# A change to a kernel

A Trainium2 kernel in Tile. Each change is traced through the code before it is run; then its result is given, and at the end why.

## The inputs

From the reference program:

~~~python
D_MODEL = 2048
BATCH = 1
SEQ = 256
DEPTH = 2
S5_WIDTH = D_MODEL
S5_GROUP = 16
S5_GROUPS = S5_WIDTH // S5_GROUP
S5_STATE = 64
S5_DT_MIN = 1e-3
S5_DT_MAX = 1e-1
ATT_HEADS = 16
ATT_HEAD_DIM = D_MODEL // ATT_HEADS
Q_LORA = 512
KV_LORA = 512
IDX_HEADS = 16
IDX_DIM = 128
IDX_TOPK = 256
Q_BLOCK = 128
DSA_IN_WIDTH = Q_LORA + KV_LORA + IDX_DIM + IDX_HEADS
REL_BUCKETS = 32
REL_MAX_DIST = 128
MOE_GROUPS = 4
MOE_PER_GROUP = 8
MOE_EXPERTS = MOE_GROUPS * MOE_PER_GROUP
MOE_TOPK = 2
MOE_FF = 256
DN_ALPHA = (2 * DEPTH) ** 0.25
DN_BETA = (8 * DEPTH) ** -0.25
N_S5_LAYERS = (DEPTH + 1) // 2
N_DSA_LAYERS = DEPTH // 2
LN_EPS = 1e-5
RMS_EPS = 1e-6
kernel_name = "hybrid_s5_dsa_hmoe_deepnorm"
~~~

The reference program's inputs, by name, type and shape:

~~~text
x: float32 [1, 256, 2048]
rel_bias: float32 [32, 16]
s5_w_in: float32 [1, 2048, 2048]
s5_a_re: float32 [1, 128, 64]
s5_a_im: float32 [1, 128, 64]
s5_log_dt: float32 [1, 128]
s5_b_re: float32 [1, 128, 64, 16]
s5_b_im: float32 [1, 128, 64, 16]
s5_c_re: float32 [1, 128, 16, 64]
s5_c_im: float32 [1, 128, 16, 64]
s5_d: float32 [1, 128, 16]
s5_w_glu: float32 [1, 2048, 2048]
s5_w_out: float32 [1, 2048, 2048]
dsa_w_in: float32 [1, 2048, 1168]
dsa_q_norm: float32 [1, 512]
dsa_kv_norm: float32 [1, 512]
dsa_w_uq: float32 [1, 512, 2048]
dsa_w_qidx: float32 [1, 512, 2048]
dsa_w_uk: float32 [1, 16, 128, 512]
dsa_w_uv: float32 [1, 16, 512, 128]
dsa_w_out: float32 [1, 2048, 2048]
moe_w_group: float32 [2, 2048, 4]
moe_b_group: float32 [2, 4]
moe_w_expert: float32 [2, 2048, 32]
moe_b_expert: float32 [2, 32]
moe_w_gate: float32 [2, 32, 2048, 256]
moe_w_up: float32 [2, 32, 2048, 256]
moe_w_down: float32 [2, 32, 256, 2048]
ln_mix_g: float32 [2, 2048]
ln_mix_b: float32 [2, 2048]
ln_ffn_g: float32 [2, 2048]
ln_ffn_b: float32 [2, 2048]
~~~

## The kernel

This version passes the check below. Parts that the changes do not touch are left out, as marked.

~~~python
import itertools
import math
from contextlib import ExitStack
import concourse.bass as bass
import concourse.tile as tile
from concourse import mybir
from concourse.bass import ds
from concourse._compat import with_exitstack
F32 = mybir.dt.float32
F32R = mybir.dt.float32r
BF16 = mybir.dt.bfloat16
I32 = mybir.dt.int32
AF = mybir.ActivationFunctionType
OP = mybir.AluOpType
AX = mybir.AxisListType
D = 2048
L = 256
P = 128
KC = D // P
CB = 512
NBLK = D // CB
GP = 16
NST = 64
NPAIR = 64
ALPHA = 4.0 ** 0.25
MAGIC = 1.5 * 2.0 ** 23
# ... lines 27 to 32 stand in the diff
TOPK = 64
NEXP = 32
CAP = 32
WCAP = 64
NQ = NEXP // 4
FF = 256
# ... lines 39 to 43 left out
def dram(ap, offset, dims):
    return bass.AP(tensor=ap.tensor, offset=ap.offset + offset, ap=dims)
@with_exitstack
def kernel_body(ctx: ExitStack, tc: tile.TileContext, A, out):
    nc = tc.nc
    V, S, G, T = nc.vector, nc.scalar, nc.gpsimd, nc.tensor
    const = ctx.enter_context(tc.tile_pool(name="const", bufs=1))
    ringp = ctx.enter_context(tc.tile_pool(name="ring", bufs=RING))
    accp = ctx.enter_context(tc.tile_pool(name="accp", bufs=1, reuse_waits="tile"))
    def mm(o, l, r, start, stop):
        T.matmul(o, l, r, start=start, stop=stop)
    def keep_warm(p, n):
        for _ in range(n):
            mm(p[:, 0:P], ident, ident, True, True)
# ... lines 58 to 61 left out
    def parts(src, dst):
        S.activation(dst[0], src, AF.Copy)
        V.tensor_tensor(dst[1], src, dst[0].bitcast(F32), op=OP.subtract)
# ... lines 65 to 72 left out
    def new_acc():
        accs.append(accp.tile([P, 2, D], F32, name="acc", tag="acc"))
    plan = []
    issued = []
    spare, spare_pool, last_spare = set(), [None], {}
    def issue():
        i = len(issued)
        if i < len(plan):
            t = (spare_pool[0] if i in spare else ringp).tile([P, 4096], F32, name="ring", tag="ring")
            plan[i](t)
            issued.append(t)
    taken = [0]
    def take():
        t = issued[taken[0]]
        taken[0] += 1
        return t
    def col_block(w, cols, rows_p, rows_c):
        def f(t):
            nc.sync.dma_start(t.rearrange("p (c n) -> p c n", c=KC),
                              dram(w, cols, [[rows_p, P], [rows_c, KC], [1, CB // 2]]))
        return f
    between = []
    def w_in_first(t):
        for k in range(2):
            nc.sync.dma_start(t.rearrange("p (c n) -> p c n", c=KC)[:, 8 * k:8 * k + 8],
                              dram(A["s5_w_in"], k * 8 * D, [[KC * D, P], [D, 8], [1, CB // 2]]))
            while between:
                between.pop(0)()
    def w_in_blk(b):
        return col_block(A["s5_w_in"], b * 256, KC * D, D)
    def w_glu_blk(b):
        return col_block(A["s5_w_glu"], b * 256, D, P * D)
    def out_blk(w, b, h):
        def f(t):
            nc.sync.dma_start(t.rearrange("p (c n) -> p c n", c=8),
                              dram(w, h * 8 * P * D + b * CB, [[D, P], [P * D, 8], [1, CB]]))
        return f
    def gb(g, b, i):
        def f(t):
            nc.sync.dma_start(t[:, 0:D], dram(A[g], i * D, [[0, P], [1, D]]))
            nc.sync.dma_start(t[:, D:2 * D], dram(A[b], i * D, [[0, P], [1, D]]))
        return f
# ... lines 115 to 125 stand in the diff
                plan.append(out_blk(A["s5_w_out"], b, h))
        plan.append(gb("ln_mix_g", "ln_mix_b", 0))
    accs = []
    class _Acc:
        def __getitem__(self, k):
            return accs[-1][k]
    acc = _Acc()
    ident = const.tile([P, P], F32, name="ident")
    def iota_diff(t):
        G.iota(t, pattern=[[1, P]], base=0, channel_multiplier=-1, allow_small_or_imprecise_dtypes=True)
    iota_diff(ident)
    V.tensor_scalar(ident, ident, 0.0, None, op0=OP.is_equal)
    def bucket_runs():
# ... lines 139 to 143 left out
        arr = [int(b[max(255 - i, 0)]) for i in range(384)]
        runs, st = [], 0
        for i in range(1, 385):
            if i == 384 or arr[i] != arr[st]:
                runs.append((st, i, arr[st]))
                st = i
        return runs
    lnp = ctx.enter_context(tc.tile_pool(name="lnp", bufs=1))
    drp = ctx.enter_context(tc.tile_pool(name="dad", bufs=1, space=bass.MemoryType.DRAM))
    scr = drp.tile([HEADS, P, 384], F32, name="scr")
    def bias_rows(relT, arr):
# ... lines 155 to 166 stand in the diff
            for c2 in range(2):
                for h in range(2):
                    T.transpose(p[:, c2 * 256 + h * 128:c2 * 256 + (h + 1) * 128], src[:, h, c + c2::KC], ident)
            S.activation(xT[:, c - c0:c - c0 + 2, :], p.rearrange("p (a b) -> p a b", a=2), AF.Copy)
    def s5():
        with ExitStack() as ph:
            big = ph.enter_context(tc.tile_pool(name="s5big", bufs=2, reuse_waits="tile"))
            late = ExitStack()
            prm = late.enter_context(tc.tile_pool(name="s5p", bufs=1, reuse_waits="tile"))
            prep, pbs = ExitStack(), ExitStack()
            keep = pbs.enter_context(tc.tile_pool(name="s5k", bufs=1, side="right", reuse_waits="tile"))
            ppb = pbs.enter_context(tc.tile_pool(name="s5pb", bufs=1, side="right", space=bass.MemoryType.PSUM, reuse_waits="tile"))
            tmp = prep.enter_context(tc.tile_pool(name="s5t", bufs=1, side="right", reuse_waits="tile"))
            pu = ph.enter_context(tc.tile_pool(name="s5u", bufs=1, space=bass.MemoryType.PSUM, reuse_waits="tile"))
            pro = prep.enter_context(tc.tile_pool(name="s5pro", bufs=3, space=bass.MemoryType.PSUM, reuse_waits="tile"))
            def small(name, shape):
                return tmp.tile(shape, F32, name=name)
            are = small("are", [64, 128]); aim = small("aim", [64, 128]); ldt = small("ldt", [64, 2])
            x = big.tile([P, 2, D], F32, name="x", tag="big")
            nc.sync.dma_start(ldt, dram(A["s5_log_dt"], 0, [[2, 64], [1, 2]]))
# ... lines 187 to 193 stand in the diff
                    nc.sync.dma_start(braw[i], dram(A[n], 0, [[P * GP, 64], [GP, P], [1, GP]]))
            between.append(load_b)
            issue()
            tbp = late.enter_context(tc.tile_pool(name="s5tb", bufs=2, reuse_waits="tile"))
            crp = late.enter_context(tc.tile_pool(name="s5c", bufs=3, reuse_waits="tile"))
            cr = {}
            def st_cr(cb, eng):
                cr[cb] = [crp.tile([P, NST], F32, name=f"cr{i}") for i in range(2)]
                for i, n in enumerate(("s5_c_re", "s5_c_im")):
                    eng.dma_start(cr[cb][i], dram(A[n], cb * P * NST, [[NST, P], [1, NST]]))
            for cb in range(3):
# ... lines 205 to 218 stand in the diff
                k = small(name + "k", [64, n]); f = small(name + "f", [64, n]); q = small(name + "q", [64, n])
                e = keep.tile([64, n], F32, name=name + "e"); s = small(name + "s", [64, n])
                si = tmp.tile([64, n], I32, name=name + "si")
                xc = small(name + "x", [64, n])
                fill = list(fill)
                def nxt():
# ... lines 225 to 230 left out
                V.tensor_scalar(k, k, MAGIC, None, op0=OP.subtract)
# ... lines 232 to 248 left out
                    nxt()
                return e, s
            v64 = lambda t: t.rearrange("p (a b) -> p a b", a=2)
            xr = small("xr", [64, 128]); th = small("th", [64, 128])
            phi = small("phi", [64, 128])
            t1 = small("t1", [64, 128]); t2 = small("t2", [64, 128]); fr = small("fr", [64, 128])
# ... lines 255 to 267 stand in the diff
                    S.activation(tb[cb][1][:, j, :], iot, AF.Identity, scale=PHI[:, pr:pr + 1], bias=cmag)
            def st_f(cb):
                V.scalar_tensor_tensor(fl(tb[cb][0]), fl(tb[cb][1]), MAGIC, fl(tb[cb][0]), op0=OP.subtract, op1=OP.subtract)
            keep_warm(pro.tile([P, 512], F32, name="mm"), W_S5[0])
            dt, _ = expm1_exp("dt", ldt, 2, [])
            V.tensor_scalar(are, are, -1e-4, None, op0=OP.min)
            dtb = dt[:, :, None].to_broadcast([64, 2, 64])
            V.tensor_tensor(v64(xr), v64(are), dtb, op=OP.mult)
            V.tensor_tensor(v64(th), v64(aim), dtb, op=OP.mult)
            def angle():
                V.tensor_tensor(fr, phi, t1, op=OP.subtract)
                S.activation(sn, fr, AF.Sin, scale=TWO_PI)
                S.activation(sh, fr, AF.Sin, scale=PI_LO)
            def to_phi():
# ... lines 282 to 288 stand in the diff
            pus = {}
            def st_u(cb, c0=0, c1=KC):
# ... lines 291 to 299 stand in the diff
                    mm(p[:, 0:L], w[:, c, (cb % 2) * 128:(cb % 2 + 1) * 128], xT[:, c, :], c == 0, c == KC - 1)
                if c1 < KC:
# ... lines 302 to 308 stand in the diff
                transpose_x(x, xT, pro, (2 * k,))
                if 2 <= k < 6:
                    st_u(0, 2 * (k - 2), 2 * (k - 1))
            r, em1 = expm1_exp("r", xr, 128, [
                lambda: V.tensor_scalar(phi, th, 1.0 / (2.0 * math.pi), None, op0=OP.mult),
                lambda: V.tensor_scalar(t1, phi, MAGIC, MAGIC, op0=OP.add, op1=OP.subtract),
                lambda: x_tr(0), lambda: x_tr(1), angle, to_phi, lambda: x_tr(2),
                lambda: V.tensor_tensor(den, are, are, op=OP.mult),
                lambda: V.tensor_tensor(t1, aim, aim, op=OP.mult),
                lambda: V.tensor_tensor(den, den, t1, op=OP.add),
                lambda: V.scalar_tensor_tensor(s2, sh, -2.0, sh, op0=OP.mult, op1=OP.mult)])
            zT = big.tile([P, KC, L], F32, name="zT", tag="big")
            pb = [ppb.tile([P, GP, 64], F32, name=f"pb{i}", bufs=1) for i in range(2)]
            def st_pb(i, g):
                for k in range(8 * g, 8 * g + 8):
                    T.transpose(pb[i][:, k, :], braw[i][:, :, k], ident[0:64, 0:64])
# ... lines 325 to 331 left out
            V.tensor_tensor(ni, r, sn, op=OP.mult)
            V.reciprocal(den, den)
            V.scalar_tensor_tensor(nr, s2, 1.0, em1, op0=OP.add, op1=OP.mult)
            V.tensor_tensor(t1, ni, aim, op=OP.mult)
            V.tensor_tensor(nr, nr, s2, op=OP.add)
            V.tensor_tensor(ki, ni, are, op=OP.mult)
            V.tensor_tensor(kr, nr, are, op=OP.mult)
            V.tensor_tensor(t2, nr, aim, op=OP.mult)
            V.tensor_tensor(kr, kr, t1, op=OP.add)
            V.tensor_tensor(ki, ki, t2, op=OP.subtract)
            V.tensor_tensor(kr, kr, den, op=OP.mult)
# ... lines 343 to 442 stand in the diff
                V.scalar_tensor_tensor(y, uT[cb], DD[:, cb:cb + 1], yp[:, 0:L], op0=OP.mult, op1=OP.add)
                S.activation(y2, y, AF.Square, scale=math.sqrt(0.044715))
            def st_g2(cb):
                y, y2, yp = yy[cb]
                V.scalar_tensor_tensor(y2, y2, 1.0, y, op0=OP.add, op1=OP.mult)
                S.activation(y2, y2, AF.Tanh, scale=SQ2PI)
            def st_g3(cb):
# ... lines 450 to 455 stand in the diff
                             start=(cb == 0 and ob % 2 == 0), stop=cb == KC - 1, skip_group_check=True)
            gx = []
            def st_x(c0, c1):
                if c0 == 0:
                    gx.extend((pu.tile([P, 2, L], F32, name="u"), take().rearrange("p (c n) -> p c n", c=KC)))
                for c in range(c0, c1):
# ... lines 462 to 524 stand in the diff
            st_glu(cb - 1, range(NG))
            st_y(cb); st_g1(cb); st_g2(cb); st_g3(cb)
            st_x(14, 15)
            st_glu(cb, range(NG))
            st_x(15, 16)
            for _ in range(NG // 2 + 1):
                issue()
            sT = [big.tile([P, KC, L], F32R, name="sTr", tag="big")]
            tgs = []
# ... lines 534 to 541 stand in the diff
                S.activation(tg, src, AF.Tanh, scale=0.25)
                V.scalar_tensor_tensor(tg, tg, 1.0, zT[:, ob, :], op0=OP.add, op1=OP.mult)
                tgs.append((ob, tg))
            late.close()
            wk = ph.enter_context(tc.tile_pool(name="s5w2", bufs=1, reuse_waits="tile"))
            spl = ph.enter_context(tc.tile_pool(name="s5sp", bufs=3, reuse_waits="tile"))
# ... lines 548 to 555 stand in the diff
                ws[i] = split(spl, ws["w"][:, (i % 8) * 512:(i % 8 + 1) * 512])
                if i % 8 == 7:
                    issue()
            w_split(0)
            todo = [lambda ob=ob: st_sig(ob, gl[ob // 2][:, ob % 2, :]) for ob in range(NG)]
            todo += [lambda ob=ob: st_sig(NG + ob, gx[0][:, ob, :]) for ob in range(2)]
            for c in range(0, KC, 4):
                parts(fl(zT[:, c:c + 4]), [fl(t[:, c:c + 4]) for t in (zr, zl)])
                if c == 0:
# ... lines 565 to 571 stand in the diff
                    for i, (a, b) in enumerate(((0, 0), (0, 1), (1, 0))):
                        for c2 in range(2):
                            for k in range(2):
                                n = c2 * 256 + k * 128
                                T.matmul(pg[:, k, :], ws[8 * o + c // 2][a][:, n:n + 128], (zr, zl)[b][:, c + c2, :],
                                         start=c + c2 + k + i == 0, stop=c + c2 == KC - 1 and i == 2, skip_group_check=True)
# ... lines 578 to 586 stand in the diff
            return out_proj(lambda c, h: [t[:, c, h * 128:(h + 1) * 128] for t in sT], po, spl, todo)()
    def out_proj(parts_of, pmm, spl, todo=()):
        stt = lnp.tile([P, 2, NBLK, 6], F32, name="ln_st")
        w, ws, po, rest, at = {}, {}, {}, list(todo), [0]
        N = 16 * NBLK
        def w_split(i):
            if i >= N:
                return
            if i % 8 == 0:
                w[0] = take().rearrange("p (c n) -> p c n", c=8)
# ... lines 597 to 599 left out
        def evac(b, h):
            bs = slice(b * CB, (b + 1) * CB)
            p = po[b][h]
            rest.append(lambda: V.scalar_tensor_tensor(acc[:, h, bs], acc[:, h, bs], ALPHA, p, op0=OP.mult, op1=OP.add))
            rest.append(lambda: V.bn_stats(stt[:, h, b, :], acc[:, h, bs]))
# ... lines 605 to 614 left out
                    po[b] = [pmm[b % 2].tile([P, 512], F32, name="mm") for _ in range(2)]
# ... lines 616 to 647 left out
    def ln_start(stt):
        if isinstance(stt, tuple):
            stt, gbt = stt
        else:
            gbt = take()
# ... lines 653 to 657 left out
        return mv, ve, gbt[:, 0:D], gbt[:, D:2 * D]
    def layer_norm(stt):
        mv, ve, g, b = ln_start(stt)
        cut = lambda t, q: t.rearrange("p (k c) -> p k c", c=KC)[:, :, 4 * q:4 * q + 4]
        def centre(q, h):
            V.scalar_tensor_tensor(cut(acc[:, h], q), cut(acc[:, h], q), mv[:, h, 0:1], cut(g, q), op0=OP.subtract, op1=OP.mult)
        rs = newton_rsqrt(ve, 2, [lambda q=q, h=h: centre(q, h) for q in range(2) for h in range(2)])
        def shift(q, h):
            V.scalar_tensor_tensor(cut(acc[:, h], q), cut(acc[:, h], q), rs[:, h:h + 1], cut(b, q), op0=OP.mult, op1=OP.add)
        return centre, shift, rs
    def last_norm(stt):
        with ExitStack() as ph:
            one = ph.enter_context(tc.tile_pool(name="fin", bufs=1, reuse_waits="tile"))
            ps = ph.enter_context(tc.tile_pool(name="finp", bufs=1, space=bass.MemoryType.PSUM, reuse_waits="tile"))
# ... lines 672 to 683 left out
            N = CB
            cs = [slice(c, c + N) for c in range(0, D, N)]
            row = ident[0:1, 0:1].to_broadcast([1, P])
            po = []
            for k, s in enumerate(cs):
                po.append(ps.tile([P, N], F32, name=f"po{k}"))
                mm(po[k], row, b[0:1, s], True, False)
            keep_warm(ps.tile([P, N], F32, name="junk"), W_END)
            def centre(h, s):
                V.scalar_tensor_tensor(acc[:, h, s], acc[:, h, s], mv[:, h, 0:1], g[:, s], op0=OP.subtract, op1=OP.mult)
            def store(h, s):
                nc.sync.dma_start(dram(out, h * P * D + s.start, [[D, P], [1, N]]), acc[:, h, s])
# ... lines 696 to 699 left out
            V.tensor_scalar(dg, ident, y[:, 1:2], None, op0=OP.mult)
            def shift(k):
                s = cs[k]
                V.scalar_tensor_tensor(acc[:, 0, s], acc[:, 0, s], y[:, 0:1], b[:, s], op0=OP.mult, op1=OP.add)
# ... lines 704 to 706 left out
            for k, s in enumerate(cs):
                if k > 1:
                    centre(1, s)
                mm(po[k], dg, acc[:, 1, s], False, True)
                S.activation(acc[:, 1, s], po[k], AF.Copy)
# ... lines 712 to 715 left out
    def gu_part(n, li, e, half):
        def f(t):
            for i in range(2):
                nc.sync.dma_start(t[:, i * D:(i + 1) * D],
                                  dram(A[n], (li * NEXP + e + i) * D * FF + half * 8 * FF, [[KC * FF, P], [1, 8 * FF]]))
        return f
    def dn_cols(li, e, half):
        def f(t):
            for j in range(2):
                nc.sync.dma_start(t[:, j * D:(j + 1) * D].rearrange("p (j n) -> p j n", j=2),
                                  dram(A["moe_w_down"], (li * NEXP + e + j) * FF * D + half * 1024,
                                       [[2 * D, P], [D, 2], [1, 1024]]))
        return f
    def dn_all(li, e):
        def f(t):
            nc.sync.dma_start(t, dram(A["moe_w_down"], (li * NEXP + e) * FF * D, [[2 * D, P], [1, 2 * D]]))
        return f
    def plan_moe(li):
        todo = []
        for qd in range(NQ):
            if qd == NQ - 1:
                at_gb = len(todo)
                todo.append(lambda t: None)
            for half in range(2):
                for n in ("moe_w_gate", "moe_w_up"):
                    for i in range(2):
                        todo.append(gu_part(n, li, 4 * qd + 2 * i, half))
            if qd < NQ - 1:
                for e in range(4):
                    todo.append(dn_all(li, 4 * qd + e))
            else:
                for half in range(2):
                    for i in range(2):
                        todo.append(dn_cols(li, 4 * qd + 2 * i, half))
        i = RING - 1
        while i < len(todo):
            spare.add(len(plan) + i)
            last_spare[li] = len(plan) + i
            i += RING + (i + RING < at_gb)
        plan.extend(todo)
    def moe(li, stt):
        with ExitStack() as ph:
            pool = lambda st, n, b, **k: st.enter_context(tc.tile_pool(name=n, bufs=b, reuse_waits="tile", **k))
            PS = dict(space=bass.MemoryType.PSUM)
# ... lines 760 to 763 left out
            prp = pool(pre, "mopre", 1, side="right")
# ... lines 765 to 773 left out
            G.dma_start(wge, dram(A["moe_w_group"], li * D * 4, [[KC * 4, P], [4, KC], [1, 4]]))
            G.dma_start(wex, dram(A["moe_w_expert"], li * D * NEXP, [[KC * NEXP, P], [NEXP, KC], [1, NEXP]]))
            bT = prp.tile([P, KC], F32, name="bT")
            G.dma_start(bT, dram(A["ln_mix_b"], li * D, [[KC, P], [1, KC]]))
            rbias = prp.tile([P, 36], F32, name="rbias")
            G.dma_start(rbias[:, 0:32], dram(A["moe_b_expert"], li * 32, [[0, P], [1, 32]]))
            G.dma_start(rbias[:, 32:36], dram(A["moe_b_group"], li * 4, [[0, P], [1, 4]]))
            S.activation(wr[:, :, 0:32], wex, AF.Copy)
            S.activation(wr[:, :, 32:36], wge, AF.Copy)
# ... lines 783 to 785 left out
            G.tensor_tensor(bw, wr, bT[:, :, None].to_broadcast([P, KC, 36]), op=OP.mult)
            gbr = sm("gbr", [8, 2, 256], F32R); gbl = sm("gbl", [8, 2, 256], F32R)
            id8 = sm("id8", [8, 8], F32R)
            for i, n in enumerate(("ln_ffn_g", "ln_ffn_b")):
                G.dma_start(gb8[:, i], dram(A[n], li * D, [[256, 8], [1, 256]]))
            slot1 = sm("slot1", [P, WCAP])
            G.iota(slot1, pattern=[[1, WCAP]], base=1, channel_multiplier=0, allow_small_or_imprecise_dtypes=True)
            slotp = sm("slotp", [P, 1])
            for j in range(4):
                G.iota(slotp[CAP * j:CAP * j + CAP], pattern=[[1, 1]], base=1, channel_multiplier=1,
                       allow_small_or_imprecise_dtypes=True)
            identb = sm("identb", [P, P], BF16)
            G.tensor_copy(identb, ident)
            trib = sm("trib", [P, P], BF16)
            G.memset(trib, 1.0)
            G.affine_select(trib, trib, pattern=[[1, P]], compare_op=OP.is_gt, fill=0.0, base=0, channel_multiplier=-1)
            oneb = sm("oneb", [P, P], BF16)
            G.memset(oneb, 1.0)
            gl = sm("gl", [P, 2, 16]); el = sm("el", [P, 2, 40])
            rp = sm("rp", [P, 2, 2, 8]); gr8 = sm("gr8", [P, 2, 8])
            for t in (gl, el, rp, gr8):
                G.memset(t, PAD)
            G.tensor_copy(id8, ident[0:8, 0:8])
            G.tensor_copy(gbr, gb8)
            G.tensor_tensor(gbl, gb8, gbr.bitcast(F32), op=OP.subtract)
            sbw = prp.tile([P, 36], F32, name="sbw")
            xT += [prp.tile([P, 4, L], F32, name=f"xT{i}") for i in range(1, 4)]
            xr = one.tile([P, 2, D], F32R, name="xr")
            xl = one.tile([P, 2, D], F32R, name="xl")
            pl = plg.tile([P, 2, 256], F32, name="pl")
            pjk = pool(pre, "mjk", 2, side="right", **PS)
# ... lines 817 to 825 left out
            keep_warm(pmm.tile([P, 512], F32, name="mm"), 8)
            centre, shift, rs = layer_norm(stt)
# ... lines 828 to 877 left out
            p = pmm.tile([P, 512], F32, name="mm")
# ... lines 879 to 887 left out
            pt = pl.rearrange("p a b -> p (a b)")
# ... lines 889 to 920 left out
            wk = pool(ph, "mow", 2)
# ... lines 922 to 930 left out
            def xs_tile():
                return wk.tile([P, KC, P], F32, name="xs")
            def gather(ohr, q, xs):
                p = pmm.tile([P, 512], F32, name="mm")
# ... lines 935 to 943 left out
                p = pmm.tile([P, 512], F32, name="mm")
# ... lines 945 to 954 left out
            def act_part(gu, g):
                sg = wk.tile([P, FF], F32, name="sg", bufs=1)
                S.activation(sg, gu[:, 0:FF], AF.Silu)
                hh = wk.tile([P, FF], F32, name="hh", bufs=1)
# ... lines 959 to 961 left out
                p = pmm.tile([P, 512], F32, name="mm")
# ... lines 963 to 969 left out
                    p = pmm.tile([P, 512], F32, name="mm")
# ... lines 971 to 989 left out
            def scatter(y, sc, b, h, first=False):
                ps = psc.tile([P, 512], F32, name="ps")
# ... lines 992 to 1008 left out
                p = pmm.tile([P, 512], F32, name="mm")
# ... lines 1010 to 1071 left out
                            p = pmm.tile([P, 512], F32, name="mm")
# ... lines 1073 to 1117 left out
            for qd in range(NQ):
# ... lines 1119 to 1133 left out
                hh = act_part(gu, gsl[qd])
# ... lines 1135 to 1176 left out
    def dsa(stt):
        att = 128.0 ** -0.5
        spans = ((0, 0, 128), (1, 128, 384))
        with ExitStack() as ph:
            pool = lambda st, n, b, **k: st.enter_context(tc.tile_pool(name=n, bufs=b, reuse_waits="tile", **k))
            PS = dict(space=bass.MemoryType.PSUM)
# ... lines 1183 to 1192 left out
            for h, a, b in spans:
                G.affine_select(cpen[:, a:b], cpen[:, a:b], pattern=[[-1, b - a]], compare_op=OP.is_ge, fill=NEG,
                                base=h * 128, channel_multiplier=1)
# ... lines 1196 to 1198 left out
            ki = one.tile([P, 2, 144], F32, name="ki")
            CUTS = (0, 390, 780, 1168)
            ps = ExitStack()
            ptr = pool(ph, "dtr", 2, **PS)
            pj = pool(ps, "dpj", 1, **PS)
            pp = [[pj.tile([P, 512], F32, name=f"pj{h}{i}") for h in range(2)] for i in range(3)]
# ... lines 1205 to 1275 left out
            wk = pool(ph, "daw", 2)
# ... lines 1277 to 1327 left out
            rs = st_rs(todo[2:])
# ... lines 1329 to 1335 left out
                p = pmm.tile([P, 512], F32, name="mm")
# ... lines 1337 to 1410 left out
                p2 = [(pmm, poo)[o % 2].tile([P, 512], F32, name="mm") for _ in range(2)]
# ... lines 1412 to 1426 left out
            hk, uk, sc, pe, pt, sms, wu = {}, {}, {}, {}, {}, {}, {}
# ... lines 1428 to 1450 left out
                p = pmm.tile([P, 512], F32, name="mm")
# ... lines 1452 to 1475 left out
            def st_pt(hd):
                p = poo.tile([P, 512], F32, name="mm")
                for i in range(3):
                    T.transpose(p[:, i * 128:(i + 1) * 128], pe[hd][:, i * 128:(i + 1) * 128], ident)
                pt[hd] = wk.tile([P, 384], F32, name="pT")
                V.tensor_copy(pt[hd], p[:, 0:384])
            def st_o(hd):
                po = poo.tile([P, 512], F32, name="mm")
# ... lines 1484 to 1538 left out
def kernel(**inputs):
# ... lines 1540 to 1551 left out
    for i, (shape, dtype) in enumerate(_OUTS):
        dt = _mybir.dt.from_np(_np.dtype(dtype))
        outs.append(nc.dram_tensor(f"out_{i}_dram", shape, dt, kind="ExternalOutput").ap())
# ... lines 1555 to 1559 left out
~~~

## The check

Each version is built for the chip and then run in the instruction-level simulator with its race detector on. The run must end, and the outputs must be finite and agree with the reference within bounds. A version can fail by a data race, a semaphore race, a deadlock, NaN or inf, wrong values, a read of memory that it has not written, or a refusal by the build. The simulator fills memory that was never written with NaN and refuses most reads of bytes that still belong to an earlier tile. Tile gives a tile its slot at its first write; tiles of one tag take their slots in the order in which the code first writes them, while other ready work may be reordered; a deadlock over slots is found when the kernel is built.

## Change 1, to the kernel above

~~~diff
--- before.py
+++ after.py
@@ -27,6 +27,7 @@
 TWO_PI = 6.2831850051879883
 PI_LO = TWO_PI / 2
 SQ2PI = math.sqrt(2.0 / math.pi)
+C2 = L // 2
 LN_EPS = 1e-5
 RMS_EPS = 1e-6
 HEADS = 16
@@ -115,11 +116,12 @@
     def plan_s5():
         plan.append(w_in_first)
         plan.append(w_in_blk(1))
-        for b in range(4):
+        plan.append(w_in_blk(2))
+        for b in range(2):
             plan.append(w_glu_blk(b))
+        for b in range(3, 8):
+            plan.append(w_in_blk(b))
         for b in range(2, 8):
-            plan.append(w_in_blk(b))
-        for b in range(4, 8):
             plan.append(w_glu_blk(b))
         for b in range(4):
             for h in range(2):
@@ -155,12 +157,13 @@
         G.dma_start(relT, dram(A["rel_bias"], 0, [[1, HEADS], [HEADS, 32]]))
         for s0, s1, b in bucket_runs():
             G.tensor_copy(arr[:, s0:s1], relT[:, b:b + 1].to_broadcast([HEADS, s1 - s0]))
-        G.dma_start(scr, arr[:, None, :].to_broadcast([HEADS, P, 384]))
-    def load_x(dst, between=None):
+    def bias_out(arr, k):
+        G.dma_start(scr[:, 32 * k:32 * k + 32], arr[:, None, :].to_broadcast([HEADS, 32, 384]))
+    def load_x(dst, between=None, apart=P * D, step=D):
         for h in range(2):
             if h and between:
                 between()
-            nc.sync.dma_start(dst[:, h], dram(A["x"], h * P * D, [[D, P], [1, D]]))
+            nc.sync.dma_start(dst[:, h], dram(A["x"], h * apart, [[step, P], [1, D]]))
     def transpose_x(src, xT, pool, cs, c0=0):
         for c in cs:
             p = pool.tile([P, 512], F32, name="mm")
@@ -187,7 +190,7 @@
             def small_loads():
                 nc.sync.dma_start(are, dram(A["s5_a_re"], 0, [[128, 64], [1, 128]]))
                 nc.sync.dma_start(aim, dram(A["s5_a_im"], 0, [[128, 64], [1, 128]]))
-            load_x(x, small_loads)
+            load_x(x, small_loads, D, 2 * D)
             braw = [small(f"braw{i}", [64, P, GP]) for i in range(2)]
             def load_b():
                 for i, n in enumerate(("s5_b_re", "s5_b_im")):
@@ -205,14 +208,18 @@
                 st_cr(cb, nc.sync)
             for _ in range(RING - 1):
                 issue()
-            iot = prm.tile([P, L], F32, name="iot")
-            G.iota(iot, pattern=[[1, L]], base=0, channel_multiplier=0, allow_small_or_imprecise_dtypes=True)
+            iot = prm.tile([P, C2], F32, name="iot")
+            G.iota(iot, pattern=[[2, C2]], base=0, channel_multiplier=0, allow_small_or_imprecise_dtypes=True)
             cmag = prm.tile([P, 1], F32, name="cmag"); V.memset(cmag, MAGIC)
             chpi = prm.tile([P, 1], F32, name="chpi"); V.memset(chpi, math.pi / 2)
             par = prm.tile([P, 2], F32, name="par")
             V.tensor_reduce(par[:, 0:1], ident.rearrange("p (a b c) -> p a b c", a=4, b=2)[:, :, 0, :],
                             axis=AX.XY, op=OP.add)
             V.tensor_scalar(par[:, 1:2], par[:, 0:1], -1.0, 1.0, op0=OP.mult, op1=OP.add)
+            bd = prm.tile([P, P], F32, name="bd")
+            bdr = prm.tile([P, 8], F32, name="bdr")
+            V.tensor_reduce(bdr, ident.rearrange("p (a b) -> p a b", a=8), axis=AX.X, op=OP.add)
+            G.tensor_copy(bd.rearrange("p (a b) -> p a b", a=8), bdr[:, :, None].to_broadcast([P, 8, 16]))
             warm = small("warm", [1, 1])
             S.activation(warm, cmag[0:1], AF.Silu)
             def expm1_exp(name, x, n, fill):
@@ -255,13 +262,13 @@
             sn = small("sn", [64, 128]); sh = small("sh", [64, 128])
             s2 = small("s2", [64, 128]); nr = small("nr", [64, 128]); ni = small("ni", [64, 128])
             den = small("den", [64, 128]); kr = keep.tile([64, 128], F32, name="kr"); ki = keep.tile([64, 128], F32, name="ki")
-            pp = prm.tile([P, 5, 64], F32, name="pp")
-            RR, PHI, KR, KI, DD = (pp[:, i, :] for i in range(5))
+            pp = prm.tile([P, 10, 64], F32, name="pp")
+            RR, PHI, KR, KI, AI, AR, NAI, KR2, KI2, DD = (pp[:, i, :] for i in range(10))
             tb = {}
             fl = lambda t: t.rearrange("p a b -> p (a b)")
             def st_km(cb, j0=0, j1=4):
                 if j0 == 0:
-                    tb[cb] = [tbp.tile([P, 4, L], F32, name=n) for n in ("ang", "kk")]
+                    tb[cb] = [tbp.tile([P, 4, C2], F32, name=n) for n in ("ang", "kk")]
                 for j in range(j0, j1):
                     pr = 4 * cb + j
                     S.activation(tb[cb][0][:, j, :], iot, AF.Copy, scale=PHI[:, pr:pr + 1])
@@ -282,7 +289,7 @@
                 pt = pro.tile([P, 512], F32, name="mm")
                 T.transpose(pt[:, 64:128], phi, ident[0:64, 0:64])
                 V.tensor_copy(PHI, pt[:, 64:128])
-            NG = 8
+            NG = 4
             gl = []
             win, wgl = {}, {}
             uT, bt, ct, ec, gg = {}, {}, {}, {}, {}
@@ -291,9 +298,6 @@
                 if c0 == 0:
                     if cb % 2 == 0:
                         win[cb // 2] = take().rearrange("p (c n) -> p c n", c=KC)
-                        if cb == 2:
-                            for i in range(NG // 2):
-                                wgl[i] = take().rearrange("p (c n) -> p c n", c=KC)
                     pus[cb] = pu.tile([P, 512], F32, name="u")
                 w, p = win[cb // 2], pus[cb]
                 for c in range(c0, c1):
@@ -302,7 +306,7 @@
                     return
                 if cb % 2 == 1:
                     issue()
-                uT[cb] = wk.tile([P, L], F32, name="uT", bufs=3)
+                uT[cb] = wk.tile([P, L], F32, name="uT", bufs=4)
                 S.activation(uT[cb], p[:, 0:L], AF.Copy)
             xT = big.tile([P, KC, L], F32, name="xT", tag="big")
             def x_tr(k):
@@ -343,100 +347,137 @@
             V.tensor_tensor(ki, ki, den, op=OP.mult)
             st_f(0)
             pt = pro.tile([P, 512], F32, name="mm")
-            for i, q in ((0, r), (2, kr), (3, ki)):
+            for i, q in enumerate((r, kr, ki, ni, nr)):
                 T.transpose(pt[:, i * 64:(i + 1) * 64], q, ident[0:64, 0:64])
-            V.tensor_copy(pp[:, 0, :], pt[:, 0:64])
-            V.tensor_copy(pp[:, 2:4, :], pt[:, 128:256].rearrange("p (a b) -> p a b", a=2))
-            E = accp.tile([P, 2, 64, 2, GP], F32, name="E", tag="acc")
-            G.memset(E[:, :, 0:16], 0.0)
-            G.memset(E[:, :, 16:64], 0.0)
+            V.tensor_copy(pp[:, 2:5, :], pt[:, 64:256].rearrange("p (a b) -> p a b", a=3))
+            V.tensor_scalar(AR, pt[:, 256:320], 1.0, None, op0=OP.add)
+            S.activation(RR, pt[:, 0:64], AF.Square)
+            S.activation(NAI, pt[:, 192:256], AF.Copy, scale=-1.0)
+            E = accp.tile([P, 2, 2, 64, GP], F32, name="E", tag="acc")
             prep.close()
             wk = late.enter_context(tc.tile_pool(name="s5w", bufs=2, reuse_waits="tile"))
-            d16 = wk.tile([16, 128], F32, name="d16", tag="y", bufs=1)
+            w1 = wk.tile([P, 64], F32, name="w1", tag="y", bufs=1)
+            w2 = wk.tile([P, 64], F32, name="w2", tag="y2", bufs=1)
+            V.tensor_tensor(KR2, KR, AR, op=OP.mult)
+            V.tensor_tensor(w1, KI, NAI, op=OP.mult)
+            V.tensor_tensor(KI2, KR, AI, op=OP.mult)
+            V.tensor_tensor(w2, KI, AR, op=OP.mult)
+            V.tensor_tensor(KR2, KR2, w1, op=OP.add)
+            V.tensor_tensor(KI2, KI2, w2, op=OP.add)
+            d16 = wk.tile([16, 128], F32, name="d16", bufs=1)
             G.dma_start(d16, dram(A["s5_d"], 0, [[128, 16], [1, 128]]))
             def make_E(q, n=1):
                 sl, w = slice(16 * q, 16 * (q + n)), 16 * n
-                mt = [wk.tile([P, 4, L], F32, name=f"p{i}", tag=f"p{i}", bufs=1).rearrange("p a b -> p (a b)")[:, 0:GP * w].rearrange(
+                mt = [wk.tile([P, 4, C2], F32, name=f"p{i}", tag=f"p{i}", bufs=1).rearrange("p a b -> p (a b)")[:, 0:GP * w].rearrange(
                     "p (b c) -> p b c", b=GP) for i in range(4)]
-                krb = KR[:, None, sl].to_broadcast([P, GP, w])
-                kib = KI[:, None, sl].to_broadcast([P, GP, w])
-                for i, (k, c) in enumerate(((0, krb), (1, kib), (0, kib), (1, krb))):
-                    V.tensor_tensor(mt[i], pb[k][:, :, sl], c, op=OP.mult)
-                for hh in range(2):
-                    ps = slice(64 * hh, 64 * hh + 64)
-                    vv = [m[ps].rearrange("p a b -> p b a") for m in mt]
-                    V.tensor_tensor(E[ps, 0, sl, hh, :], vv[0], vv[1], op=OP.subtract)
-                    V.tensor_tensor(E[ps, 1, sl, hh, :], vv[2], vv[3], op=OP.add)
-            bias_rows(wk.tile([HEADS, 32], F32, name="relT", tag="y2", bufs=1),
-                      wk.tile([HEADS, 384], F32, name="arr", tag="ct", bufs=3))
+                for s, (k0, k1) in enumerate(((KR2, KI2), (KR, KI))):
+                    krb = k0[:, None, sl].to_broadcast([P, GP, w])
+                    kib = k1[:, None, sl].to_broadcast([P, GP, w])
+                    for i, (k, c) in enumerate(((0, krb), (1, kib), (0, kib), (1, krb))):
+                        V.tensor_tensor(mt[i], pb[k][:, :, sl], c, op=OP.mult)
+                    vv = [m.rearrange("p a b -> p b a") for m in mt]
+                    V.tensor_tensor(E[:, s, 0, sl, :], vv[0], vv[1], op=OP.subtract)
+                    V.tensor_tensor(E[:, s, 1, sl, :], vv[2], vv[3], op=OP.add)
+            arr = wk.tile([HEADS, 384], F32, name="arr", bufs=1)
+            bias_rows(wk.tile([HEADS, 32], F32, name="relT", bufs=1), arr)
             ps, gs_ = ExitStack(), ExitStack()
             pbx = ps.enter_context(tc.tile_pool(name="s5bx", bufs=1, space=bass.MemoryType.PSUM, reuse_waits="tile"))
-            py = pu2 = ps.enter_context(tc.tile_pool(name="s5y", bufs=1, space=bass.MemoryType.PSUM, reuse_waits="tile"))
+            py = ps.enter_context(tc.tile_pool(name="s5y", bufs=1, space=bass.MemoryType.PSUM, reuse_waits="tile"))
             def st_ec(cb):
                 ec[cb] = [wk.tile([P, 2, NST], F32, name=f"ec{i}") for i in range(2)]
                 for i in range(2):
                     for j in range(2):
                         S.activation(ec[cb][i][:, j, :], cr[cb][i], AF.Copy, scale=par[:, j:j + 1])
-            def st_tr(cb, p=None):
-                if p is None:
-                    p = pu.tile([P, 512], F32, name="u")
+            ebs = [prm.tile([P, 4, 4, 2, GP], F32, name=f"eb{i}") for i in range(3)]
+            for t in ebs:
+                G.memset(t, 0.0)
+            def st_eb(cb):
+                for hh in range(2):
+                    h = slice(64 * hh, 64 * hh + 64)
+                    G.tensor_copy(ebs[cb % 3][h, :, :, hh, :], E[h, :, :, 4 * cb:4 * cb + 4].rearrange("p s i q k -> p (s i) q k"))
+            def both(cb, s, i):
+                return ebs[cb % 3][:, 2 * s + i].rearrange("p q h k -> p (q h k)")
+            ptc, k0 = {}, {}
+            def st_tr(cb):
+                p = ptr.tile([P, 512], F32, name="te")
+                for s in range(2):
+                    for i in range(2):
+                        n = (2 * s + i) * 128
+                        T.transpose(p[:, n:n + 128], both(cb, s, i), ident)
+                pc = ptc[cb] = ptr.tile([P, 512], F32, name="tc")
                 for i in range(2):
-                    T.transpose(p[:, i * 128:(i + 1) * 128],
-                                E[:, i, 4 * cb:4 * cb + 4].rearrange("p a b c -> p (a b c)"), ident)
-                    T.transpose(p[:, 256 + i * 128:256 + (i + 1) * 128], ec[cb][i].rearrange("p a b -> p (a b)"), ident)
-                bt[cb] = wk.tile([P, 2, P], F32, name="bt")
-                S.activation(bt[cb], p[:, 0:256].rearrange("p (a b) -> p a b", a=2), AF.Copy)
-                ct[cb] = wk.tile([P, 3, P], F32, name="ct", bufs=3)
-                S.activation(ct[cb][:, 0, :], p[:, 256:384], AF.Copy)
-                S.activation(ct[cb][:, 1:3, :], p[:, 256:512].rearrange("p (a b) -> p a b", a=2), AF.Copy, scale=-1.0)
+                    T.transpose(pc[:, i * 128:(i + 1) * 128], ec[cb][i].rearrange("p a b -> p (a b)"), ident)
+                ct[cb] = wk.tile([P, 2, 2, P], F32, name="ct", bufs=4)
+                S.activation(ct[cb][:, 1, 0, :], pc[:, 0:128], AF.Copy)
+                S.activation(ct[cb][:, 1, 1, :], pc[:, 128:256], AF.Copy, scale=-1.0)
+                bt[cb] = wk.tile([P, 2, 2, P], F32, name="bt", bufs=2)
+                S.activation(bt[cb].rearrange("p a b c -> p (a b c)"), p, AF.Copy)
+            def st_k0(cb):
+                for i in range(2):
+                    mm(ptc[cb][:, 256:384], both(cb, 1, i), ct[cb][:, 1, i, :], i == 0, i == 1)
+            def st_ca(cb):
+                t = wk.tile([P, 2, P], F32, name="ca", bufs=1).rearrange("p a (q k) -> p a q k", q=4)
+                c = [ct[cb][:, 1, i, :].rearrange("p (q k) -> p q k", q=4)[:, None].to_broadcast([P, 2, 4, 32]) for i in range(2)]
+                o = ct[cb][:, 0].rearrange("p a (q k) -> p a q k", q=4)
+                f = [pp[:, j:j + 2, 4 * cb:4 * cb + 4][:, :, :, None].to_broadcast([P, 2, 4, 32]) for j in (5, 4)]
+                V.tensor_tensor(o, c[0], f[0], op=OP.mult)
+                V.tensor_tensor(t, c[1], f[1], op=OP.mult)
+                V.tensor_tensor(o, o, t, op=OP.add)
+            def st_k0e(cb):
+                k0[cb] = wk.tile([P, P], F32, name="k0", bufs=3)
+                V.tensor_tensor(k0[cb], ptc[cb][:, 256:384], bd, op=OP.mult)
             def st_sc(cb):
                 ang, kk = map(fl, tb[cb])
                 S.activation(kk, ang, AF.Abs)
                 S.activation(ang, ang, AF.Sin, scale=-TWO_PI)
                 S.activation(kk, kk, AF.Sin, scale=-TWO_PI, bias=chpi)
             bx = {}
-            def st_bu(cb, b2):
-                bx[cb, b2] = pbx.tile([P, 2, 2, L], F32, name="bx")
-                for i in range(2):
-                    for j in range(2):
-                        q = 2 * b2 + j
-                        rs = slice(32 * q, 32 * q + 32)
-                        mm(bx[cb, b2][:, j, i, :], bt[cb][rs, i, :], uT[cb][rs, :], True, True)
-            def st_in(cb, b2):
-                if b2 == 0:
-                    gg[cb] = [wk.tile([P, 4, L], F32, name=n, bufs=1) for n in ("gr", "gi")]
-                t = [wk.tile([P, 2, L], F32, name=n, bufs=1) for n in ("t1", "t2")]
-                sl = slice(2 * b2, 2 * b2 + 2)
-                st, ctb = (tb[cb][i][:, sl, :] for i in range(2))
-                gr, gi = (gg[cb][i][:, sl, :] for i in range(2))
-                br, bi = bx[cb, b2][:, :, 0, :], bx[cb, b2][:, :, 1, :]
+            def st_bu(cb):
+                p = bx[cb] = pbx.tile([P, 4, 2, C2], F32, name="bx")
+                for q0 in range(2):
+                    for i in range(2):
+                        for s in range(2):
+                            for q in (q0, q0 + 2):
+                                rs = slice(32 * q, 32 * q + 32)
+                                mm(p[:, q, i, :], bt[cb][rs, s, i, :], uT[cb][rs, s * C2:(s + 1) * C2], s == 0, s == 1)
+            def st_in(cb):
+                gg[cb] = [wk.tile([P, 4, C2], F32, name=n, bufs=1) for n in ("gr", "gi")]
+                t = [wk.tile([P, 4, C2], F32, name=n, bufs=1) for n in ("t1", "t2")]
+                st, ctb = tb[cb]
+                gr, gi = gg[cb]
+                br, bi = bx[cb][:, :, 0, :], bx[cb][:, :, 1, :]
                 V.tensor_tensor(gr, br, ctb, op=OP.mult)
                 V.tensor_tensor(t[0], bi, st, op=OP.mult)
                 V.tensor_tensor(t[1], br, st, op=OP.mult)
                 V.tensor_tensor(gi, bi, ctb, op=OP.mult)
                 V.tensor_tensor(fl(gr), fl(gr), fl(t[0]), op=OP.add)
                 V.tensor_tensor(fl(gi), fl(gi), fl(t[1]), op=OP.subtract)
-            def st_scan(cb, b2):
-                for j in range(2 * b2, 2 * b2 + 2):
+            def st_scan(cb):
+                for j in range(4):
                     pr = 4 * cb + j
-                    rb = RR[:, pr:pr + 1].to_broadcast([P, L])
+                    rb = RR[:, pr:pr + 1].to_broadcast([P, C2])
                     for g in gg[cb]:
                         V.tensor_tensor_scan(g[:, j, :], rb, g[:, j, :], 0.0, op0=OP.mult, op1=OP.add)
             prods = {}
             def st_p(cb):
                 st, ctb = map(fl, tb[cb])
                 gr, gi = map(fl, gg[cb])
-                p = [wk.tile([P, 4, L], F32, name=f"p{i}", tag=f"p{i}", bufs=1) for i in range(4)]
-                for i, (a, b) in enumerate(((gr, ctb), (gi, st), (gr, st), (gi, ctb))):
-                    V.tensor_tensor(fl(p[i]), a, b, op=OP.mult)
+                p = [wk.tile([P, 4, C2], F32, name=f"p{i}", tag=f"p{i}", bufs=1) for i in range(4)]
+                V.tensor_tensor(fl(p[0]), gr, ctb, op=OP.mult)
+                V.scalar_tensor_tensor(fl(p[1]), gi, -1.0, st, op0=OP.mult, op1=OP.mult)
+                V.tensor_tensor(fl(p[2]), gr, st, op=OP.mult)
+                V.tensor_tensor(fl(p[3]), gi, ctb, op=OP.mult)
                 prods[cb] = p
             yy = {}
             def st_y(cb):
                 yp = py.tile([P, 512], F32, name="yp")
-                for i, ci in enumerate((0, 1, 2, 2)):
-                    for q in range(4):
-                        mm(yp[32 * q:32 * q + 32, 0:L], ct[cb][:, ci, 32 * q:32 * q + 32], prods[cb][i][:, q, :],
-                           i == 0, i == 3)
+                T.matmul(yp[:, 0:C2], k0[cb], uT[cb][:, 0:C2], start=True, stop=False, skip_group_check=True)
+                for i in range(4):
+                    for s in range(2):
+                        for q in range(4):
+                            o, m = yp[32 * q:32 * q + 32], prods[cb][i][:, q, :]
+                            T.matmul(o[:, C2:L] if s else o[:, 1:C2], ct[cb][:, s, i // 2, 32 * q:32 * q + 32],
+                                     m if s else m[:, 0:C2 - 1], start=False, stop=i == 3, skip_group_check=True)
                 yy[cb] = [wk.tile([P, L], F32, name="y", tag="y", bufs=1), wk.tile([P, L], F32, name="y2", bufs=1), yp]
             def st_g1(cb):
                 y, y2, yp = yy[cb]
@@ -450,6 +491,9 @@
                 y, y2, yp = yy[cb]
                 V.scalar_tensor_tensor(zT[:, cb, :], y2, 1.0, y, op0=OP.add, op1=OP.mult)
             def st_glu(cb, obs):
+                if not wgl:
+                    for i in range(NG // 2):
+                        wgl[i] = take().rearrange("p (c n) -> p c n", c=KC)
                 for ob in obs:
                     w = wgl[ob // 2]
                     T.matmul(gl[ob // 2][:, ob % 2, :], w[:, cb, (ob % 2) * 128:(ob % 2 + 1) * 128], zT[:, cb, :],
@@ -462,63 +506,73 @@
                     for k in range(2):
                         T.matmul(gx[0][:, k, :], gx[1][:, c, k * 128:(k + 1) * 128], zT[:, c, :],
                                  start=c + k == 0, stop=c == KC - 1, skip_group_check=True)
-            make_E(0)
+            make_E(0, 2)
+            st_eb(0)
             st_ec(0)
             st_sc(0)
             st_u(0, 8, KC)
-            make_E(1)
-            pt = py.tile([P, 512], F32, name="yp")
-            st_tr(0, pt)
-            st_bu(0, 0)
+            st_u(1)
             pt = py.tile([P, 512], F32, name="yp")
             T.transpose(pt[:, 0:16], d16, ident[0:16, 0:16])
             V.tensor_copy(DD[:, 0:16], pt[:, 0:16])
+            st_eb(1)
+            st_eb(2)
+            make_E(2, 2)
+            pbs.close()
+            ptr = gs_.enter_context(tc.tile_pool(name="s5tr", bufs=1, side="right", space=bass.MemoryType.PSUM, reuse_waits="tile"))
+            pgl = gs_.enter_context(tc.tile_pool(name="s5g", bufs=1, side="right", space=bass.MemoryType.PSUM, reuse_waits="tile"))
+            gl += [pgl.tile([P, 2, L], F32, name=f"gl{i}") for i in range(NG // 2)]
+            st_tr(0)
             st_km(1)
-            st_ec(1); st_u(1, 0, 8)
+            st_ec(1)
+            st_u(2, 0, 8)
+            st_bu(0)
+            st_k0(0)
+            st_ca(0)
+            st_k0e(0)
+            st_tr(1)
+            st_u(2, 8, KC)
             for cb in range(KC):
                 nx = cb + 2
-                st_in(cb, 0)
+                st_in(cb)
                 if cb:
                     st_y(cb - 1)
+                if cb + 1 < KC:
+                    st_k0(cb + 1)
                 if cb > 1:
-                    st_glu(cb - 2, range(0, NG // 2))
-                st_bu(cb, 1)
-                if cb == 0:
-                    st_u(1, 8, KC); st_tr(1)
+                    st_glu(cb - 2, range(NG))
                 if cb:
                     st_g1(cb - 1)
                 if cb + 1 < KC:
-                    st_f(cb + 1); st_sc(cb + 1)
-                st_scan(cb, 0)
+                    st_bu(cb + 1)
+                    st_f(cb + 1)
+                    st_sc(cb + 1)
+                st_scan(cb)
                 if cb:
                     st_g2(cb - 1)
+                if cb + 1 < KC:
+                    st_ca(cb + 1)
+                    st_k0e(cb + 1)
                 if nx < KC:
                     st_ec(nx)
-                    st_u(nx)
-                else:
-                    st_x(*((0, 9) if nx == KC else (9, 14)))
-                st_in(cb, 1)
+                    if nx + 1 < KC:
+                        st_u(nx + 1, 0, 8)
+                    st_tr(nx)
+                    if nx + 1 < KC:
+                        st_u(nx + 1, 8, KC)
+                if nx + 1 >= KC:
+                    st_x(*((0, 6), (6, 12), (12, 14))[nx + 1 - KC])
                 if cb:
                     st_g3(cb - 1)
-                if cb + 1 < KC:
-                    st_bu(cb + 1, 0)
-                if nx < KC:
-                    st_tr(nx)
                 if nx + 1 < KC:
                     st_cr(nx + 1, G)
+                    st_eb(nx + 1)
                 if nx == KC:
                     new_acc()
                     load_x(accs[-1])
-                st_scan(cb, 1)
-                if cb == 0:
-                    make_E(2, 2)
+                if 4 <= cb < 8:
+                    bias_out(arr, cb - 4)
                 st_p(cb)
-                if cb == 1:
-                    pbs.close()
-                    pgl = gs_.enter_context(tc.tile_pool(name="s5g", bufs=1, side="right", space=bass.MemoryType.PSUM, reuse_waits="tile"))
-                    gl += [pgl.tile([P, 2, L], F32, name=f"gl{i}") for i in range(NG // 2)]
-                if cb > 1:
-                    st_glu(cb - 2, range(NG // 2, NG))
                 if nx < KC:
                     st_km(nx)
             cb = KC - 1
@@ -534,8 +588,10 @@
             def st_sig(ob, src):
                 if tgs:
                     o1, t1 = tgs.pop()
-                    S.activation(sT[0][:, o1], t1, AF.Copy, scale=0.25)
-                    V.scalar_tensor_tensor(sT[1][:, o1], t1, 0.25, sT[0][:, o1].bitcast(F32), op0=OP.mult, op1=OP.subtract)
+                    t1 = t1.rearrange("p (s c) -> p s c", s=2)
+                    o = [t[:, o1].rearrange("p (c s) -> p s c", s=2) for t in sT]
+                    S.activation(o[0], t1, AF.Copy, scale=0.25)
+                    V.scalar_tensor_tensor(o[1], t1, 0.25, o[0].bitcast(F32), op0=OP.mult, op1=OP.subtract)
                 if src is None:
                     return
                 tg = wk.tile([P, L], F32, name="tg", tag="tg", bufs=3)
@@ -548,8 +604,9 @@
             sT.append(wk.tile([P, KC, L], F32R, name="sTl"))
             zr, zl = (wk.tile([P, KC, L], F32R, name=n) for n in ("zr", "zl"))
             ws = {}
+            NO = (KC - NG - 2) // 2
             def w_split(i):
-                if i >= 24:
+                if i >= 8 * NO:
                     return
                 if i % 8 == 0:
                     ws["w"] = take()
@@ -565,7 +622,7 @@
                     w_split(1)
             ps.close()
             pmm = ph.enter_context(tc.tile_pool(name="s5mm", bufs=3, space=bass.MemoryType.PSUM, reuse_waits="tile"))
-            for o in range(3):
+            for o in range(NO):
                 pg = pmm.tile([P, 2, L], F32, name="mm")
                 for c in range(0, KC, 2):
                     w_split(8 * o + c // 2 + 2)
@@ -578,9 +635,9 @@
                     if todo:
                         todo.pop(0)()
                 todo += [lambda ob=ob, k=k, pg=pg: st_sig(ob + k, pg[:, k, :]) for k in range(2) for ob in (NG + 2 + 2 * o,)]
-                if o == 2:
+                if o == NO - 1:
                     todo.append(lambda: st_sig(0, None))
-                if o == 1:
+                if o == NO - 2:
                     gs_.close()
                     po = [ph.enter_context(tc.tile_pool(name=f"s5po{i}", bufs=2, side="right", space=bass.MemoryType.PSUM,
                                                         reuse_waits="tile")) for i in range(2)]
~~~

### Trace

1. The hunks in order.
- `C2 = L // 2` = 128.
- `plan_s5`: ring loads reordered to w_in 0,1,2, w_glu 0,1, w_in 3..7, w_glu 2..7.
- `bias_out` splits the `scr` store into four; `load_x` gains strides.
- x is loaded with even tokens in h=0 and odd tokens in h=1.
- `iot` is [P,128], step 2; new `bd`, `bdr`.
- `pp` has 10 rows; `tb` shrinks to C2.
- `NG = 4`; the `wgl` takes move to `st_glu`; `uT` bufs=4.
- New `E` layout, `w1`, `w2`, `ebs`, PSUM pool `ptr` (tags te, tc), `k0`, `ca`; `bx` is [P,4,2,128]; `st_y` rewritten.
- New prologue and loop; `st_sig` re-interleaves tokens; `NO` = (16-4-2)/2 = 5.

2. Does take order match plan order? Takes: `st_u(0)` w_in0, `st_u(2,0,8)` w_in1. Trip cb=1 runs `st_u(4,0,8)`: w_in2. Trip cb=2 runs `st_glu(0)`: w_glu0, w_glu1. Trips 3,5,7,9,11 take w_in3..7. Trip 13 has nx+1=16, so `st_x(0,6)` takes w_glu2. `w_split` takes five, w_glu3..7. This equals the plan. w_glu2 covers ob 4,5, matching `NG + ob`, and o=0 starts at `NG + 2` = 6, so o=4 ends at ob 15.

3. Is each take already issued? The value of RING is left out. Issues come after odd `st_u`: one at `st_u(1)`, then at trips 0,2,4,... At trip 2, five takes need RING+2 ≥ 5. At trip 13, plan index 10 needs RING+8 ≥ 11. The old order took six by `st_u(2)` with RING+1 issued, so RING ≥ 5 and both bounds hold. After the loop there are `NG // 2 + 1` = 3 issues for the three released tiles wgl0, wgl1 and gx.

4. PSUM banks. Before `pbs.close()`: pb is 2 × [P,16,64] f32 = 4 banks, pu 1, `bx` 4·2·128·4 B = 4 KiB = 2 banks, yp 1: 8 in total. After it: pu 1, bx 2, yp 1, te 1, tc 1, gl 2: again 8. `st_x` takes tag "u" at trip 13, after `st_u(15)` finished in trip 12.

5. Single-slot tag tc. `st_tr(cb)` writes `pc`; its last reader is `st_k0e(cb)`. Prologue: tr(0), k0(0), k0e(0), tr(1). Trip cb: k0(cb+1), k0e(cb+1), then tr(cb+2). Each reader precedes the next write, so no slot cycle forms. Tags y and y2: `w1` and `w2` are fully read before `yy` writes them. `ebs[cb%3]`: `st_eb(cb+3)` comes after `st_k0(cb)` (trip cb-1) and `st_tr(cb)`. The last read of `E` is `st_eb(15)` at trip 12, and `new_acc()` runs at trip 14.

6. Accumulation bits in tc: transposes into 0:256, then `st_k0` with `i == 0` start into 256:384. The start clears bits only, and both matmuls of the group are adjacent, so the sum is right.

7. Accumulation bits in `st_y`: the `k0` matmul starts over all 128 partitions, writing 0:128. Columns 128:256 have cleared bits, so i=0, s=1 overwrites and later matmuls add. Columns 1:128 add onto the k0 term. The outputs are column tiles of one row tile, and such tiles may share a bank.

8. The algebra. `RR` = r², `iot` steps by 2, h(odd) = a²h + aB·u_even + B·u_odd, which is s=0 with KR2/KI2 and s=1 with KR/KI. In `st_ca`, f[0] = rows 5,6 (AR, NAI), f[1] = rows 4,5 (AI, AR), and c1 = -Ci. This gives o0 = Cr·AR - Ci·AI and o1 = -Cr·AI - Ci·AR, the real and negated imaginary parts of C·a. The sign moved into `p[1]` lets `i // 2` select ct. `bd` masks 16×16 blocks. The values are consistent.

9. Bank layout of `bx`: q occupies 2·128·4 B = 1 KiB. So q=0,1 lie in bank 0 and q=2,3 in bank 1. Each matmul uses `bt[cb][rs, s, i, :]` with `rs = slice(32*q, 32*q+32)`: K=32, M=128. Each q is its own row tile and writes all four quadrants. In the old code a tile [P,2,2,256] gave each j a 2 KiB bank, so each row tile had its own bank inside a tile.

10. Groups per bank in `st_bu`, run by hand. q0=0, i=0: q0 s0 (start, bank 0), q2 s0 (start, bank 1), q0 s1, q2 s1. Then i=1 likewise. In each bank a group closes before the next start, so no group loses its bits.

11. Row tiles per bank in `st_bu`. The last two matmuls of q0=0 are (q=0,i=1,s=1) into bank 0 columns 128:256 and (q=2,i=1,s=1) into bank 1. The next is (q=1,i=0,s=0), from row tile 32, into bank 0 columns 256:384, followed by q=3 from row tile 96 into bank 1. What separates row tile 0 from row tile 32 in bank 0? Only one matmul of row tile 64.

12. Does that one matmul order them? The Trainium skill, "TensorE: Matmul & The Clock Gate", states that matmuls in distinct row groups run concurrently, starting about 4 ns apart; start and end are in program order, but the spans overlap. A 128-column matmul lasts far longer than two such gaps. So q=0, q=2 and q=1 can be in flight together. The Trainium skill, "PSUM — Partial Sum Buffer", states that different row tiles cannot access one bank at once, that software must synchronise them, and that this raises a collision or gives wrong sums.

13. Does any line add a wait? The column ranges are disjoint, so there is no data dependency. `bt[cb]` is written whole by one activation and `uT[cb]` by one, so the q=1 matmul waits on nothing new. Tile gives two TensorE instructions queue order only, and `p` is a single tile with no manual dependency. The writes from row tiles 0 and 32 into bank 0, and from 64 and 96 into bank 1, are unordered. This first occurs at `st_bu(0)` in the prologue.

14. Remaining places. `E` loses its memset, but `make_E(0,2)` and `make_E(2,2)` write all 64 pairs for both s and i. `mt` needs GP·w = 512 elements of 4·128 = 512. `ebs` is zeroed before `st_eb`. `DD[:, 0:16]` is written before `st_g1`. `bias_out` k=0..3 covers all 128 rows of `scr`, and `arr` has its own tag. GpSimd touches SBUF only. The SBUF total cannot be formed; most C2 tiles halve while `ebs` adds 6 KiB.

15. Weighing. Plan order, slots, banks, written-bits and the algebra all close. The one open fault is in `st_bu`: two row tiles write the same PSUM bank with no wait between them, on every call, first at `st_bu(0)`. No build refusal follows from the printed lines. The forecast is a PSUM bank conflict reported as a race; a pass would need the one intervening matmul to be counted as enough separation.

Verdict before the run: it fails with a data race (chance of passing: 35 in 100).

### Result

The version failed with a data race.

~~~text
PsumBankConflict: PSUM bank conflict (core 0): PE WRITE(bx_576) and the earlier PE WRITE(bx_576) both use PSUM bank 1, partitions 0-31, and nothing orders them: the earlier instruction is PE instruction #148 and engine PE is only synchronized with PE instructions through #133. PSUM collision: two Tensor Engine matmuls from different row tiles (stationary operands at SBUF partitions 0 and 32, tiling mode 32x128) write the same PSUM bank quadrant (partitions 0-127 and 0-127) without ordering. The PE array runs different row tiles of one tiling mode concurrently; on trn2 this is NRT error 1004 (PSUM_COLLISION) at 4 or more fp32 columns per matmul and silently wrong sums at 1-2 columns.
Prior Instruction I-583 :  PE Matmult out=[dt.float32@bx_576_set+128:[[1024, 128], [1, 128]]] in=[dt.float32@uT_482_set+128:[[256, 32], [1, 128]], dt.float32@bt_549_set+384:[[512, 32], [1, 128]]] start_tensor_calc=False stop_tensor_calc=True tile_size=(32, 128) tile_position=(0, 0) 
Current Instruction I-585 :  PE Matmult out=[dt.float32@bx_576_set+256:[[1024, 128], [1, 128]]] in=[dt.float32@uT_482_set+8192:[[256, 32], [1, 128]], dt.float32@bt_549_set+16384:[[512, 32], [1, 128]]] start_tensor_calc=True stop_tensor_calc=False tile_size=(32, 128) tile_position=(32, 0) 
~~~

## Trying a fix

Step 11 names this fault: I-583 (q=0, row tile 0) and I-585 (q=1, row tile 32) write one bank of `bx_576`, unordered beyond #133. A repair can give concurrent row tiles separate banks within PSUM's full eight, and a wait before each bank's next row tile.

~~~diff
--- before.py
+++ after.py
@@ -433,18 +433,20 @@
                 S.activation(kk, kk, AF.Sin, scale=-TWO_PI, bias=chpi)
             bx = {}
-            def st_bu(cb):
-                p = bx[cb] = pbx.tile([P, 4, 2, C2], F32, name="bx")
-                for q0 in range(2):
-                    for i in range(2):
-                        for s in range(2):
-                            for q in (q0, q0 + 2):
-                                rs = slice(32 * q, 32 * q + 32)
-                                mm(p[:, q, i, :], bt[cb][rs, s, i, :], uT[cb][rs, s * C2:(s + 1) * C2], s == 0, s == 1)
-            def st_in(cb):
-                gg[cb] = [wk.tile([P, 4, C2], F32, name=n, bufs=1) for n in ("gr", "gi")]
-                t = [wk.tile([P, 4, C2], F32, name=n, bufs=1) for n in ("t1", "t2")]
-                st, ctb = tb[cb]
-                gr, gi = gg[cb]
-                br, bi = bx[cb][:, :, 0, :], bx[cb][:, :, 1, :]
+            def st_bu(cb, b2):
+                p = bx[cb, b2] = pbx.tile([P, 2, 2, L], F32, name="bx")
+                for i in range(2):
+                    for s in range(2):
+                        for j in range(2):
+                            q = 2 * b2 + j
+                            rs = slice(32 * q, 32 * q + 32)
+                            mm(p[:, j, i, 0:C2], bt[cb][rs, s, i, :], uT[cb][rs, s * C2:(s + 1) * C2], s == 0, s == 1)
+            def st_in(cb, b2):
+                if b2 == 0:
+                    gg[cb] = [wk.tile([P, 4, C2], F32, name=n, bufs=1) for n in ("gr", "gi")]
+                t = [wk.tile([P, 2, C2], F32, name=n, bufs=1) for n in ("t1", "t2")]
+                sl = slice(2 * b2, 2 * b2 + 2)
+                st, ctb = (tb[cb][i][:, sl, :] for i in range(2))
+                gr, gi = (gg[cb][i][:, sl, :] for i in range(2))
+                br, bi = bx[cb, b2][:, :, 0, 0:C2], bx[cb, b2][:, :, 1, 0:C2]
                 V.tensor_tensor(gr, br, ctb, op=OP.mult)
                 V.tensor_tensor(t[0], bi, st, op=OP.mult)
@@ -527,5 +529,5 @@
             st_ec(1)
             st_u(2, 0, 8)
-            st_bu(0)
+            st_bu(0, 0)
             st_k0(0)
             st_ca(0)
@@ -535,5 +537,7 @@
             for cb in range(KC):
                 nx = cb + 2
-                st_in(cb)
+                st_in(cb, 0)
+                st_bu(cb, 1)
+                st_in(cb, 1)
                 if cb:
                     st_y(cb - 1)
@@ -545,5 +549,5 @@
                     st_g1(cb - 1)
                 if cb + 1 < KC:
-                    st_bu(cb + 1)
+                    st_bu(cb + 1, 0)
                     st_f(cb + 1)
                     st_sc(cb + 1)
~~~

Each half now puts its two row tiles in separate banks. The single `bx` slot makes the next half's matmuls wait for VectorE's reads, which themselves waited for the earlier matmuls. The pool stays at two banks, and `t1` and `t2` shrink. `bt[cb]` is still read before `st_tr(cb + 2)` reuses its slot. The remaining risk is a second fault behind the first, in `st_y`'s mixed tiles, in SBUF space or in left-out lines; a pass is likelier. Chance of passing: 80 in 100.

The patched version passed the check.

The run confirms that separate banks for the two row tiles of a half, with the single `bx` slot between halves, close the fault; it was not run on a chip. This cures it: the added wait, or an explicit drain in its place, is needed, since both halves reuse both banks. It gives up holding all four q in one `bx` tile and reading them in one `st_in` call: `st_in` now runs six operations per half, twelve per `cb`, as it did before change 1. The rest of change 1 stays. No other printed place shows the same slip.

## Why change 1 failed

The deciding rule is in the Trainium skill, "PSUM — Partial Sum Buffer": different row tiles may not write one bank at once, and software must order them. A chip is harmed too: at 128 columns, error 1004.

Before the change, each j of `[P, 2, 2, L]` filled a whole bank, and the single `bx` slot made the next pair of row tiles wait for VectorE's reads.

The trace in hindsight. Step 11 named the exact pair the message reports; steps 12 and 13 decided it. The result settles step 15's doubt: one intervening matmul is not separation.

Step 3 holds in "took six by `st_u(2)` with RING+1 issued, so RING ≥ 5": the old code issues 1 + (RING − 1), plus one at `st_u(1, 8, KC)`, and takes w_in 0, w_in 1 and four w_glu. The value of RING itself is left out. "Bank 0" in steps 9 to 13 is tile-relative; the message numbers it bank 1.

The pass of the patched version also bears out step 15 in that no second fault stood behind `st_bu` in the check, and the SBUF total that step 14 could not form fits.

To carry over. When a change alters the shape or the write order of a PSUM tile that matmuls from several row tiles write, recompute which slices share a 2 KiB bank. Check that the same quadrants of one bank are written from one row tile only, or, for two row tiles of one tiling mode, that a wait or an explicit drain stands between them; interleaving another row tile's matmul does not order them.
